# A change to a kernel

A Trainium2 kernel in raw Bass. Each change is traced through the code before it is run; then its result is given, and at the end why.

## The inputs

From the reference program:

~~~python
D_MODEL = 1024
BATCH = 1
SEQ = 256
DEPTH = 1
N_MIXERS = 2
N_ATTN_LAYERS = (DEPTH + N_MIXERS - 1) // N_MIXERS
N_FOURIER_LAYERS = DEPTH // N_MIXERS
N_DIFF_HEADS = 8
DIFF_HEAD_DIM = D_MODEL // N_DIFF_HEADS // 2
DIFF_V_DIM = 2 * DIFF_HEAD_DIM
Q_BLOCK = 128
N_FOURIER_GROUPS = 4
FOURIER_GROUP_DIM = D_MODEL // N_FOURIER_GROUPS
N_EXPERT_GROUPS = 4
EXPERTS_PER_GROUP = 4
N_EXPERTS = N_EXPERT_GROUPS * EXPERTS_PER_GROUP
EXPERT_TOP_K = 2
D_EXPERT = D_MODEL // 2
N_ADA = 6
ADA_INIT_SCALE = 0.5
EPS = 1e-6
N_ATTN_HEADS = 8
ATTN_HEAD_DIM = 64
KV_LATENT = 256
N_IDX_HEADS = 8
IDX_HEAD_DIM = 32
TOPK_MAX = 256
N_RWKV_HEADS = 8
RWKV_HEAD_DIM = 64
DECAY_LORA = 64
AAA_LORA = 64
GATE_LORA = 160
N_GROUPS = 4
EXPERTS_PER_GROUP_2 = 8
N_EXPERTS_2 = N_GROUPS * EXPERTS_PER_GROUP_2
D_EXPERT_2 = 512
TOP_K_EXPERTS = 2
NORM_EPS = 1e-6
GN_EPS = 64e-5
ATTN_W = N_ATTN_HEADS * ATTN_HEAD_DIM
RWKV_W = N_RWKV_HEADS * RWKV_HEAD_DIM
IDX_Q_W = N_IDX_HEADS * IDX_HEAD_DIM
def setup_inputs(seed=0):
    out = dict(first_inputs(seed))
    for name, value in second_inputs(seed + 1).items():
        if name != "x":
            out[name + "_2"] = value
    return out
def setup_inputs(seed=0):
    import zlib
    import numpy as np
    out = dict(_drawn_inputs(seed))
    spreads = {}
    factors = {'norm_mix': 6.666,
     'norm_ffn': 4.158,
     'attn_lam_q1': 3.155,
     'attn_lam_k1': 102.712,
     'attn_lam_q2': 6.639,
     'attn_lam_k2': 8.0,
     'attn_subln': 4.716,
     'router_group_b': 8.0,
     'router_expert_b': 7.964,
     'mix_norm_g_2': 4.313,
     'kv_norm_g_2': 28.621,
     'q_norm_g_2': 30.375,
     'k_norm_g_2': 32.938,
     'rwkv_w2_2': 5.41,
     'rwkv_a0_2': 7.459,
     'rwkv_k_k_2': 200.0,
     'rwkv_k_a_2': 8.0,
     'rwkv_ln_w_2': 200.0,
     'rwkv_ln_b_2': 197.439,
     'moe_norm_g_2': 14.388,
     'router_expert_bias_2': 32.474,
     'rwkv_w0_2': 2.686}
    for name, (base, spread) in spreads.items():
        noise = np.random.default_rng([zlib.crc32(name.encode()), seed]).standard_normal(out[name].shape)
        drawn = base * np.exp(spread * noise) if base else spread * noise
        out[name] = __import__('jax').numpy.asarray(drawn.astype(out[name].dtype))
    for name, factor in factors.items():
        out[name] = (out[name] * factor).astype(out[name].dtype)
    return out
~~~

## The kernel

This version passes the check below. Parts that the changes do not touch are left out, as marked.

~~~python
import math
from contextlib import ExitStack
import numpy as np
import concourse.bass as bass
from concourse import mybir
F32 = mybir.dt.float32
I32 = mybir.dt.int32
ALU = mybir.AluOpType
ACT = mybir.ActivationFunctionType
X = mybir.AxisListType.X
P = 128
S = 256
D = 1024
NT = S // P
KC = D // P
# ... lines 16 to 32 left out
def build(nc, inp, out, debug=None, until=99):
    ctx = ExitStack()
    with ctx:
# ... lines 36 to 38 left out
        def sem(name):
            if name not in sems:
                sems[name] = nc.alloc_semaphore(name)
            return sems[name]
# ... lines 43 to 71 left out
        before = sb("before", P)
# ... lines 73 to 90 left out
        ps = [ctx.enter_context(nc.psum_tensor(f"ps{i}", [P, 512], F32)) for i in range(8)]
        x3 = x_sb[:, :].rearrange("p (t d) -> p t d", t=NT)
        xn3 = xn_sb[:, :].rearrange("p (t d) -> p t d", t=NT)
        hT = hT_sb[:, :].rearrange("p (c s) -> p c s", c=KC)
        g_b = gate_rows[:, :].rearrange("p (g d) -> p g d", g=2)
        def cell(i, kc=8, w=512):
            return ring[:, i * CELL:i * CELL + kc * w].rearrange("p (c n) -> p c n", c=kc)
# ... lines 98 to 278 left out
        def hT_args(n, c):
            m = 2 * (n % 2) * KC
            o = (c % 2) * S
            return hT[:, c, :], ps[4 + c // 2][:, o:o + S], modc[:, m + c:m + c + 1], modc[:, m + KC + c:m + KC + c + 1]
# ... lines 283 to 314 left out
        def router_tensor(pe, k, ne):
# ... lines 316 to 318 left out
            for c in range(KC):
                hT_wait(pe, 2 * k + 1, c)
                j = c % tiles
                last = pe.matmul(ps[0][j * w:(j + 1) * w, 0:S], rw[:, c, :], hT[:, c, :], start=(c < tiles), stop=(c >= KC - tiles))
# ... lines 323 to 331 left out
        def load_attn(sp, cells):
            for i in cells:
                sp.dma_start(cell(i), w_cols(inp["attn_w_in"][0], i * 512, (i + 1) * 512)).then_inc(
# ... lines 335 to 337 left out
        def expert_cell(i):
            return cell(i) if i % 3 < 2 else cell(i, 4, 1024)
# ... lines 340 to 422 left out
            rms_vector(v, 0, 1, xn3)
            v.wait_ge(sem("colsA_psum"), 1)
            v_step(v.tensor_copy(colsA[:, 0:nA], ps[0][:, 0:nA]))
        H = 8
        U = H * NT
        qkT = tmp[:, :].rearrange("p (w h s) -> p w h s", w=2, h=H)
        v3 = xn3
        sub08 = qk_cols[:, 0:1]
        LAM_INIT = 0.8 - 0.6 * math.exp(0.0)
        sS = acc[:, 0:1536].rearrange("p (b n) -> p b n", b=3)
        aT = acc[:, 1536:2048].rearrange("p (b n) -> p b n", b=2)
        o_heads = side[:, 6144:8192]
        o3 = o_heads.rearrange("p (t d) -> p t d", t=NT)
        dist = (pos_t[:, 0:S], mask_t[:, 0:S])
        st_a = gate_t[:, 0:256]
        ADA_STEPS = (0, 2, 2, 0, 3, 3, 3, 2, 1)
        ada_at = [8 + sum(ADA_STEPS[:h]) for h in range(H + 2)]
        def fill_modc(v, count, vec_scale, vec_shift, ps_shift, ps_scale, norm_col, ada_shift, ada_scale):
            def shaped(a):
                return a.rearrange("p (j c) -> p j c", j=2) if len(ps_shift.shape) == 3 else a
            shift, scale = modc[:, vec_shift:vec_shift + KC], modc[:, vec_scale:vec_scale + KC]
            v_step(v.tensor_tensor(shaped(shift), ps_shift, shaped(ada_shift), ALU.add))
            v_step(v.tensor_tensor(shaped(scale), ps_scale, shaped(ada_scale), ALU.add))
            v.scalar_tensor_tensor(scale, scale, 1.0, norm_col, ALU.add, ALU.mult).then_inc(sem("modc_ready"), 1)
            v.wait_ge(sem("modc_ready"), count)
        def per_head(at, hs):
            return st_a[:, at:at + U].rearrange("p (t h) -> p t h", t=NT)[:, :, hs]
        def head_root(act, n, hs):
            act.wait_ge(sem("o_ms"), n + 1)
            act.activation(per_head(208, hs), per_head(224, hs), ACT.Sqrt).then_inc(sem("o_root"), 1)
        def norm_heads(v, n, hs):
            v.wait_ge(sem("o_sq"), U if n else U - 2)
            v.tensor_scalar(per_head(224, hs), per_head(128, hs), 1.0 / P, EPS, ALU.mult, ALU.add).then_inc(sem("o_ms"), 1)
            v.wait_ge(sem("o_root"), n + 1)
            v_step(v.reciprocal(per_head(240, hs), per_head(208, hs)))
            og = o_heads.rearrange("p (t h d) -> p t h d", t=NT, d=P)
            for t in range(NT):
                o_, r_ = og[:, t, hs, :], per_head(240, hs)[:, t, :]
                ins = v.tensor_tensor(o_, o_, r_.unsqueeze(2).broadcast_to((P, o_.shape[1], P)), ALU.mult)
            ins.then_inc(sem("o_normed"), 1)
        def gate_add(v, i, bank0):
            v.wait_ge(sem("gb_loaded"), 32)
            v.wait_ge(sem("g_psum"), i + 1)
            for n in range(2):
                a = g_b[:, i, n * 512:(n + 1) * 512]
                ins = v.tensor_tensor(a, ps[bank0 + n][:, :], a, ALU.add)
            ins.then_inc(sem("g_out"), 1)
        if True:
            def attention_sync(sp):
                load_ada(sp, range(8, 12))
                for i in (4, 5):
                    sp.wait_ge(sem(f"ada_used{i}"), 1)
                load_attn(sp, (1,))
                for i in (6, 7):
                    sp.wait_ge(sem(f"ada_used{i}"), 1)
                load_attn(sp, (3, 5))
                for i, m in enumerate((2, 5)):
                    sp.dma_start(g_b[:, i, :], inp["ada_b"][0:1, m * D:(m + 1) * D].broadcast_to((P, D))).then_inc(
                        sem("gb_loaded"), 16)
                load_ada(sp, range(12, 24))
                sp.wait_ge(sem("v_psum"), H // 2)
                sp.dma_start(cell(4), w_cols(inp["attn_w_out"][0], 0, 512)).then_inc(sem("wo1_loaded0"), 16)
                load_expert(sp, 0, (0, 2))
                sp.wait_ge(sem("v_psum"), H)
                sp.dma_start(cell(5), w_cols(inp["attn_w_out"][0], 512, 1024)).then_inc(sem("wo1_loaded1"), 16)
                load_expert(sp, 0, (1, 3))
            def attention_pool(pool):
                for t in range(NT):
                    last = pool.iota(dist[t], pattern=[[-1, S]], base=t * P, channel_multiplier=1,
                                     allow_small_or_imprecise_dtypes=True)
                    last.then_inc(sem("dist"), 1)
            def attention_tensor(pe):
                def project_qk(h, w, half):
                    if half == 0:
                        if h % 4 == 0:
                            pe.wait_ge(sem(f"m1_loaded{2 * w + h // 4}"), 16)
                        if h and w == 0:
                            pe.wait_ge(sem("qk_out"), h)
                    for c in range(4 * half, 4 * half + 4):
                        last = pe.matmul(ps[6][:, w * S:(w + 1) * S], cell(2 * w + h // 4)[:, c, (h % 4) * P:(h % 4 + 1) * P],
# ... lines 503 to 519 stand in the diff
                    if t == 0:
                        pe.wait_ge(sem("qk_out"), h + 1)
                    if u >= 2:
                        pe.wait_ge(sem("att_biased"), u - 1)
                    for w in range(2):
                        last = pe.matmul(ps[2 * (u % 2) + w][:, 0:S], qkT[w * 64:(w + 1) * 64, 0, h, t * P:(t + 1) * P],
                                         qkT[w * 64:(w + 1) * 64, 1, h, :], start=True, stop=True)
                    last.then_inc(sem("att_scores"), 1)
                def turn(u):
                    pe.wait_ge(sem("att_a"), u + 1)
                    if u:
                        pe.wait_ge(sem("att_aT"), u)
                    for k in range(2):
                        last = pe.transpose(ps[4][:, k * P:(k + 1) * P], sS[:, u % 3, k * P:(k + 1) * P], ident[:, :])
                    last.then_inc(sem("att_aT_psum"), 1)
# ... lines 535 to 541 stand in the diff
                        last = pe.matmul(ps[5][:, 0:P], aT[:, u % 2, k * P:(k + 1) * P],
                                         v3[:, k, h * P:(h + 1) * P], start=(k == 0), stop=(k == 1))
                    last.then_inc(sem("att_av"), 1)
                hT_wait(pe, 0)
                def rows_b():
                    pe.wait_ge(sem("rowsB_loaded"), 16 * N_ROWS_B)
                    pe.transpose(ps[5][:, 0:P], rowsB, ident[:, :]).then_inc(sem("colsB_psum"), 1)
                for h in range(H):
                    a, b = 2 * h - 2, 2 * h - 1
                    if h < H:
                        project_qk(h, 0, 0)
                    if h:
                        scores(a)
                    if h < H:
                        project_qk(h, 0, 1)
# ... lines 557 to 572 stand in the diff
                        rows_b()
                scores(U - 2)
                scores(U - 1)
                vec_ready(pe, 2)
                pe.wait_ge(sem("qk_out"), H)
                pe.wait_ge(sem("v_out"), H)
                ada_rows(pe, 2, 6, "g_psum")
                vec_ready(pe, 4)
                pe.wait_ge(sem("att_biased"), U - 1)
                ada_columns(pe, (3,), ps[1][:, 0:KC], "modc_psum", perm=True)
                turn(U - 2)
                ada_columns(pe, (4,), ps[1][:, KC:2 * KC], "modc_psum", perm=True)
                turn(U - 1)
                av(U - 2)
                av(U - 1)
            def attention_scalar(act):
                hT_scalar(act, 0)
                def exponentials(u):
                    act.wait_ge(sem("att_max"), u + 1)
                    for w in range(2):
                        x = sS[:, u % 3, w * S:(w + 1) * S]
                        act.activation(x, x, ACT.Exp, bias=st_a[:, 4 * u + w:4 * u + w + 1], scale=0.125,
                                       accum_out=st_a[:, 4 * u + 2 + w:4 * u + 3 + w]).then_inc(sem("att_exp"), 1)
                def take_turned(u):
                    act.wait_ge(sem("att_aT_psum"), u + 1)
                    act.activation(aT[:, u % 2, :], ps[4][:, 0:S], ACT.Copy).then_inc(sem("att_aT"), 1)
                def square(u):
                    h, t = u // NT, u % NT
                    act.wait_ge(sem("att_o"), u + 1)
                    if u:
                        act.wait_ge(sem("o_sq"), u)
                    act.activation(unused[:, :], o3[:, t, h * P:(h + 1) * P], ACT.Square,
                                   accum_out=st_a[:, 128 + t * H + h:129 + t * H + h]).then_inc(sem("o_sq"), 1)
                for h in range(H + 1):
                    a, b = 2 * h - 2, 2 * h - 1
                    if h == 1:
                        act.wait_ge(sem("lam_sums"), 1)
                        act.activation(lam[:, 2:4], lam[:, 0:2], ACT.Exp).then_inc(sem("lam_exp"), 1)
                    if h:
                        exponentials(a)
                        exponentials(b)
                    if h == H:
                        load_sqrt(act, 0)
                    if h >= 2:
                        square(a - 2)
                        square(b - 2)
                    if h == H:
                        head_root(act, 0, slice(0, H - 1))
                    if h < H:
                        act.wait_ge(sem("qk_psum"), h + 1)
                        act.activation(qkT[:, :, h, :], ps[6][:, :].rearrange("p (w s) -> p w s", w=2), ACT.Copy).then_inc(
                            sem("qk_out"), 1)
                    if h:
                        take_turned(a)
# ... lines 627 to 633 stand in the diff
                head_root(act, 1, slice(H - 1, H))
            def attention_vector(v):
                v.wait_ge(sem("modc_psum"), FIRST_COLS)
                turned = ps[3][:, :].rearrange("p (c j r) -> p j c r", c=4, j=4)[:, :, :, 0]
                fill_modc(v, 1, 0, KC, turned[:, 0:2, :], turned[:, 2:4, :],
                          colA("norm_mix", 0, KC), colA("ada_b", 0, KC), colA("ada_b", KC, KC))
                hT_vector(v, 0)
                v.wait_ge(sem("lam_loaded"), 64)
                for i in range(2):
                    v_step(v.tensor_tensor(lam_in[:, 2 * i, :], lam_in[:, 2 * i, :], lam_in[:, 2 * i + 1, :], ALU.mult))
                    ins = v.tensor_reduce(lam[:, i:i + 1], lam_in[:, 2 * i, :], X, ALU.add)
                ins.then_inc(sem("lam_sums"), 1)
                def lam_final():
                    v.wait_ge(sem("lam_exp"), 1)
                    v_step(v.tensor_tensor(lam[:, 4:5], lam[:, 2:3], lam[:, 3:4], ALU.subtract))
                    v_step(v.tensor_scalar(lam[:, 5:6], lam[:, 4:5], -1.0, -LAM_INIT, ALU.mult, ALU.add))
                def cols_b():
                    v.wait_ge(sem("colsB_psum"), 1)
                    v.tensor_copy(colsB[:, :], ps[5][:, 0:P]).then_inc(sem("colsB_done"), 1)
                    v.wait_ge(sem("colsB_done"), 1)
                    v_step(v.tensor_scalar(sub08, colB("attn_subln"), 1.0 - LAM_INIT, None, ALU.mult))
                v.wait_ge(sem("dist"), 2)
                for t in range(NT):
                    ins = v.scalar_tensor_tensor(dist[t], dist[t], -1.0, dist[t], ALU.mult, ALU.max)
                v_step(ins)
                def first(u):
                    h, t = u // NT, u % NT
                    v.wait_ge(sem("att_scores"), u + 1)
                    if u >= 3:
                        v.wait_ge(sem("att_aT_psum"), u - 2)
                    for w in range(2):
                        ins = v.scalar_tensor_tensor(sS[:, u % 3, w * S:(w + 1) * S], dist[t], -8.0 * 2.0 ** -(h + 1),
                                                     ps[2 * (u % 2) + w][:, 0:S], ALU.mult, ALU.add)
                    ins.then_inc(sem("att_biased"), 1)
                    v.wait_ge(sem("att_biased"), u + 1)
                    v_step(v.tensor_reduce(st_a[:, 192 + 2 * (u % 2):194 + 2 * (u % 2)],
                                           sS[:, u % 3, :].rearrange("p (w s) -> p w s", w=2), X, ALU.max))
                    v.tensor_scalar(st_a[:, 4 * u:4 * u + 2], st_a[:, 192 + 2 * (u % 2):194 + 2 * (u % 2)], -0.125, None,
                                    ALU.mult).then_inc(sem("att_max"), 1)
                def second(u):
                    v.wait_ge(sem("att_exp"), 2 * u + 2)
                    r = st_a[:, 64 + 4 * u:64 + 4 * u + 2]
                    x = sS[:, u % 3, :]
                    v_step(v.reciprocal(r, st_a[:, 4 * u + 2:4 * u + 4]))
                    v.tensor_scalar(r[:, 1:2], r[:, 1:2], lam[:, 5:6], None, ALU.mult)
                    v_step(v.tensor_scalar(x[:, 0:S], x[:, 0:S], r[:, 0:1], None, ALU.mult))
                    v.scalar_tensor_tensor(x[:, 0:S], x[:, S:2 * S], r[:, 1:2], x[:, 0:S],
                                           ALU.mult, ALU.add).then_inc(sem("att_a"), 1)
                def third(u):
                    h, t = u // NT, u % NT
                    v.wait_ge(sem("att_av"), u + 1)
                    v.tensor_copy(o3[:, t, h * P:(h + 1) * P], ps[5][:, 0:P]).then_inc(sem("att_o"), 1)
                for h in range(H + 1):
                    a, b = 2 * h - 2, 2 * h - 1
                    todo = [(i, k) for i in range(ada_at[h], ada_at[h + 1]) for k in range(2)]
                    def fill(n):
                        for _ in range(min(n, len(todo))):
                            ada_op(v, *todo.pop(0))
                    if h == 0:
                        cols_b()
                    if h:
                        first(a)
                        if h < H:
                            fill(1)
                        first(b)
                        if h == 1:
                            lam_final()
                        second(a)
                        second(b)
                        if h == H:
                            gate_add(v, 0, 6)
                            norm_heads(v, 0, slice(0, H - 1))
                        fill(2)
                        third(a)
                        fill(2)
                        third(b)
                    fill(2 * 3)
        NG = 4
        def clear_router(pool, k, ne):
            pool.memset(router_w(ne), 0.0).then_inc(sem("router_clear"), 1)
# ... lines 714 to 722 left out
        oT = hT
# ... lines 724 to 743 left out
        def output_tensor(pe):
# ... lines 745 to 759 left out
            for g in range(4):
# ... lines 761 to 765 left out
                for i, c in enumerate(OT_ORDER):
# ... lines 767 to 769 left out
                    last = pe.matmul(ps[g][:, :], oT[:, c, t * P:(t + 1) * P], cell(4 + n)[:, c, :],
# ... lines 771 to 816 left out
        def load_group(sp, quad, g, experts=(0, 4)):
            j, half = g % 6 // 2, g % 2
            if j < 2 and not opening(quad):
                two = MOE[1][j][bass.ds(4 * quad + 2 * half, 2), :, :].rearrange("e (p c) n -> p e (c n)", p=P)
# ... lines 821 to 825 left out
            o = half * 2048
# ... lines 827 to 965 left out
        def experts_quads(afterwards):
# ... lines 967 to 1001 left out
            def quads_tensor(pe):
                def gather(half):
                    for c in range(4 * half, 4 * half + 4):
                        for t in range(NT):
                            last = pe.matmul((gate_ps, up_ps)[half][:, (c % 4) * P:(c % 4 + 1) * P],
# ... lines 1007 to 1011 left out
                def project_pairs(i, g0, bank, gathered=None):
                    w = [group(g0 + e // 2)[:, e % 2 * CELL:(e % 2 + 1) * CELL].rearrange("p (c n) -> p c n", c=KC) for e in range(4)]
                    for half in range(2):
                        group_ready(i, g0 + half)
# ... lines 1016 to 1023 left out
                def project(i, g0, bank, gathered=None):
                    if g0 // 6 or not opening(i):
                        return project_pairs(i, g0, bank, gathered)
                    for half in range(2):
                        if gathered is not None:
                            pe.wait_ge(sem("q_gat_done"), gathered + half + 1)
                        group_ready(i, g0 + half)
                        w = group(g0 + half).rearrange("p (e c n) -> p e c n", e=4, c=4)
                        for c in range(4 * half, 4 * half + 4):
# ... lines 1033 to 1110 left out
            def quads_scalar(act):
                def take(half, count):
                    act.wait_ge(sem("q_gat_psum"), count)
                    for c in range(4 * half, 4 * half + 4):
                        last = act.activation(xg[:, c, :], (gate_ps, up_ps)[half][:, (c % 4) * P:(c % 4 + 1) * P],
# ... lines 1116 to 1262 left out
        def experts(k, ne, sides, afterwards):
# ... lines 1264 to 1331 left out
            def pairs_tensor(pe):
                def gather(half):
                    for c in range(4 * half, 4 * half + 4):
                        for t in range(NT):
                            last = pe.matmul((gate_ps, up_ps)[half][:, (c % 4) * P:(c % 4 + 1) * P],
# ... lines 1337 to 1413 left out
            def pairs_scalar(act):
                def take(half, count):
                    act.wait_ge(sem("gat_psum" + n), count)
                    for c in range(4 * half, 4 * half + 4):
                        last = act.activation(xg[:, c, :], (gate_ps, up_ps)[half][:, (c % 4) * P:(c % 4 + 1) * P],
# ... lines 1419 to 1561 left out
        def shifted_product(pe, m, halves=(0, 1)):
# ... lines 1563 to 1570 left out
            for c in range(4 * halves[0], 4 * halves[-1] + 4):
                last = pe.matmul(ps[SHIFT_BANKS[m]][0:n, 0:S], p2(i)[:, c, o:o + n], hT[:, c, :], start=(c == 0), stop=(c == KC - 1))
# ... lines 1573 to 1616 left out
        def p2(i, kc=8, w=512):
            return cell(i % MIX_CELLS, kc, w)
# ... lines 1619 to 1636 left out
        kv_up = cell(5)[:, 0:4, :].rearrange("p (c m) n -> p c (m n)", c=2)
# ... lines 1638 to 1641 left out
        if True:
# ... lines 1643 to 1691 left out
            def project_tensor(pe):
# ... lines 1693 to 1696 left out
                for t in range(NT):
                    if t == 0:
                        p2_ready(pe, 0)
                    for c in range(KC):
                        last = pe.matmul(ps[t][:, :], hT[:, c, t * P:(t + 1) * P], p2(0)[:, c, :], start=(c == 0), stop=(c == KC - 1))
# ... lines 1702 to 1704 left out
                for t in range(NT):
                    for c in range(KC):
                        last = pe.matmul(ps[2][:, t * S:(t + 1) * S], hT[:, c, t * P:(t + 1) * P], p2(1)[:, c, 0:S],
                                         start=(c == 0), stop=(c == KC - 1))
                last.then_inc(sem("pj_psum"), 1)
                for j in range(2):
                    for c in range(KC):
                        last = pe.matmul(ps[3][:, j * S:(j + 1) * S], p2(1)[:, c, S + j * P:S + (j + 1) * P], hT[:, c, :],
# ... lines 1713 to 1715 left out
                for c in range(KC):
                    last = pe.matmul(ps[4][:, 0:S], krep[:, c, :], hT[:, c, :], start=(c == 0), stop=(c == KC - 1))
                for t in range(NT):
                    for c in range(KC):
                        last = pe.matmul(ps[4][:, S + t * 8:S + (t + 1) * 8], hT[:, c, t * P:(t + 1) * P], wi_w[:, c, :],
# ... lines 1721 to 2039 left out
        if True:
# ... lines 2041 to 2044 left out
            def prepare_tensor(pe):
# ... lines 2046 to 2075 left out
                for m in range(4):
                    for c in range(KC):
                        last = pe.matmul(ps[2 + m // 2][:, (m % 2) * S:(m % 2 + 1) * S], p2(GATE0)[:, c, m * P:(m + 1) * P],
                                         hT[:, c, :], start=(c == 0), stop=(c == KC - 1))
# ... lines 2080 to 2200 left out
        branch_w = [cell(i, 4, 1024) for i in range(2)]
        if True:
# ... lines 2203 to 2248 left out
            def recur_tensor(pe):
                gate_count = [0]
                def gate_product():
# ... lines 2252 to 2258 left out
                    for c in range(KC):
                        last = pe.matmul(gate_bank(i)[:, 0:S], p2(GATE0 + m // 4)[:, c, (m % 4) * P:(m % 4 + 1) * P],
                                         hT[:, c, :], start=(c == 0), stop=(c == KC - 1))
# ... lines 2262 to 2457 left out
        out_w = [cell(2), side[:, CELL:2 * CELL].rearrange("p (c n) -> p c n", c=KC)]
# ... lines 2459 to 2790 left out
~~~

## The check

Each version is built for the chip and then run in the instruction-level simulator with its race detector on. The run must end, and the outputs must be finite and agree with the reference within bounds. A version can fail by a data race, a semaphore race, a deadlock, NaN or inf, wrong values, a read of memory that it has not written, or a refusal by the build. The simulator fills memory that was never written with NaN and refuses most reads of bytes that still belong to an earlier tile.

## Change 1, to the kernel above

~~~diff
--- before.py
+++ after.py
@@ -503,17 +503,18 @@
                                          hT[:, c, :], start=(c == 0), stop=(c == KC - 1))
                     if half and w:
                         last.then_inc(sem("qk_psum"), 1)
-                def project_v(h, t):
-                    if t == 0:
+                def project_v(h, half):
+                    j, t = h // 2, h % 2
+                    if t == 0 and half == 0:
                         if h % 4 == 0:
                             pe.wait_ge(sem(f"m1_loaded{4 + h // 4}"), 16)
-                        if h:
-                            pe.wait_ge(sem("v_out"), h)
-                    for c in range(KC):
-                        last = pe.matmul(ps[7][:, t * P:(t + 1) * P], hT[:, c, t * P:(t + 1) * P],
-                                         cell(4 + h // 4)[:, c, (h % 4) * P:(h % 4 + 1) * P],
+                    if half == 0 and j:
+                        pe.wait_ge(sem("v_out"), h - 1)
+                    for c in range(4 * half, 4 * half + 4):
+                        last = pe.matmul(ps[7][:, t * S:(t + 1) * S], hT[:, c, t * P:(t + 1) * P],
+                                         cell(4 + j // 2)[:, c, j % 2 * S:(j % 2 + 1) * S],
                                          start=(c == 0), stop=(c == KC - 1))
-                    if t:
+                    if half:
                         last.then_inc(sem("v_psum"), 1)
                 def scores(u):
                     h, t = u // NT, u % NT
@@ -535,7 +536,7 @@
                 def av(u):
                     h = u // NT
                     pe.wait_ge(sem("att_aT"), u + 1)
-                    pe.wait_ge(sem("v_out"), h + 1)
+                    pe.wait_ge(sem("v_out"), 2 * (h // 2) + 2)
                     if u:
                         pe.wait_ge(sem("att_o"), u)
                     for k in range(2):
@@ -557,16 +558,19 @@
                     if h:
                         scores(b)
                     project_qk(h, 1, 0)
+                    if h % 2:
+                        project_v(h, 0)
                     project_qk(h, 1, 1)
                     if h:
                         turn(a)
-                    project_v(h, 0)
+                    project_v(h, h % 2)
                     if h:
                         turn(b)
                         if h == 1:
                             pe.wait_ge(sem("colsB_done"), 1)
                         av(a)
-                    project_v(h, 1)
+                    if h % 2 == 0:
+                        project_v(h, 1)
                     if h:
                         av(b)
                     else:
@@ -627,7 +631,7 @@
                         take_turned(b)
                     if h < H:
                         act.wait_ge(sem("v_psum"), h + 1)
-                        act.activation(v3[:, :, h * P:(h + 1) * P], ps[7][:, 0:S].rearrange("p (t d) -> p t d", t=NT),
+                        act.activation(v3[:, h % 2, h // 2 * S:(h // 2 + 1) * S], ps[7][:, h % 2 * S:(h % 2 + 1) * S],
                                        ACT.Copy).then_inc(sem("v_out"), 1)
                 square(U - 2)
                 square(U - 1)
~~~

### Trace

1. The diff, hunk by hunk.
 - `project_v(h, t)` becomes `project_v(h, half)`, with `j, t = h // 2, h % 2`. The output moves from `ps[7][:, t*P:(t+1)*P]` to `ps[7][:, t*S:(t+1)*S]`, the weights become 256 columns of `cell(4 + j // 2)`, and the wait `v_out >= h` becomes `v_out >= h - 1`, only when `half == 0 and j`.
 - `av` waits for `v_out >= 2 * (h // 2) + 2`.
 - In the PE loop, odd `h` issues half 0 between the two `project_qk(h, 1, ...)` calls and half 1 after `turn(a)`. Even `h` keeps both in the old places.
 - ScalarE copies `ps[7][:, h%2*S:(h%2+1)*S]` into `v3[:, h%2, h//2*S:(h//2+1)*S]`.

2. Shapes and coverage. At h=0, columns 0:256 of `cell(4)` with token tile 0 go to ps[7] columns 0:256. At h=1, the same weights with token tile 1 go to ps[7] 256:512. At h=3, j=1, `cell(4)` columns 256:512. At h=7, j=3, `cell(5)` columns 256:512, token tile 1. The copy is [128,256] on both sides and writes v3 tile 1, columns 768:1024. The eight trips cover both tiles and all 1024 columns once. The output width is 256 fp32 in one bank, within the 512 limit.

3. Does each group get both halves in order? For h=0 the calls are `project_v(0, 0)`, then `project_v(0, 1)`. For h=1 they are `project_v(1, 0)` early, then `project_v(1, h % 2)` = half 1, and the last call is skipped. Chunk c=0 starts, c=7 stops, and `v_psum` rises once per trip. Matmuls placed between the halves go to banks 6, 4, 5 and 0 to 3, so no other group's start clears ps[7] midway. Accumulation holds.

4. Weight loads and reuse. `m1_loaded4` is waited at h=0 and `m1_loaded5` at h=4, each at half 0, and `h // 4` equals `j // 2`. The sync engine overwrites cell(4) after `v_psum >= 4`: trips 0..3 are the users of cell(4), all complete at that value. It overwrites cell(5) after 8, likewise. `project_qk(3, 1, 1)` still precedes the increment at h=3, so the expert loads gated there keep their order.

5. Can the larger wait in `av` hang? At h=1, `av(0)` needs `v_out >= 2`. PE has already issued `project_v(1, 1)` and `turn(1)`. ScalarE in trip 1 runs exponentials, the qk copy, `take_turned(0)`, `take_turned(1)`, then the V copy; each has its producer ahead of `av(0)`. At h=2, `av(2)` is head 1 and needs 2. At h=3, `av(4)` is head 2 and needs 4, with `project_v(3, 1)` already issued. At h=7, `av(12)` needs 8, likewise; the tail needs 8 as well. VectorE's `third(0)` follows `av(0)` and none of the listed ScalarE steps of trip 1 needs it. No cycle.

6. Are the bytes that `av` reads written? Head 2 uses v3 columns 256:384 for k=0 and k=1. These come from trips h=2 and h=3, increments 3 and 4, and the wait is 4. For odd head 3 the wait is again 4. v3 aliases xn; PE passes `hT_wait(pe, 0)` before any V product. The body of that helper is left out, but its place before the loop is unchanged.

7. Reuse of the same bytes in ps[7]. h=2 rewrites columns 0:256, read by copy 1, and waits for `v_out >= 1`. h=3 rewrites 256:512, read by copy 2, and waits for 2. h=7 waits for 6, whose copy is trip 5. At byte level every overwrite follows its reader.

8. Is the bank also guarded? The Trainium skill's PSUM page says TensorE writing and ScalarE reading one bank × quadrant together collide even at disjoint columns, and that the guard must be by bank. Both halves of ps[7] are one 2 KiB bank (512 fp32) on all four quadrants. The old `v_out >= h` kept PE out until the previous copy ended; the new wait lags one copy.

9. Even trips. At h=2, `project_v(2, 0)` follows `turn(2)`, which waits for `att_a >= 3`. That needs `second(2)`, which waits for the exponentials of unit 2. ScalarE issues those after the V copy of trip 1, and the skill calls its queue strict FIFO. At h=6 the chain is the same through unit 10. So the previous V copy is ordered before the write by the exponentials, without `v_out`.

10. Odd trips. At h=1, j=0, so there is no `v_out` wait. PE passes `qk_out >= 1` in `project_qk(1, 0, 0)` and in `scores(0)`; `scores(1)` adds nothing, then, after `project_qk(1, 1, 0)`, `project_v(1, 0)` writes ps[7] 256:512. ScalarE's trip 0 increments `qk_out` before its V copy of ps[7] 0:256. Nothing PE waited on comes after that copy.

11. A middle odd trip, h=3. Waits passed: `qk_out >= 3`, `att_biased >= 3` and `>= 4`, `v_out >= 2`. The copy that may be in flight is trip 2's, increment 3. `att_biased` 4 is `first(3)`, `qk_out` 3 precedes the copy, and the last `av(3)` waits for `att_aT >= 4`, which ScalarE also issues before the copy. At h=7, `v_out >= 6` leaves copy 7 free in the same way. So at h = 1, 3, 5, 7 a PE write and a ScalarE read of bank 7 are unordered.

12. Would they overlap in time? The copy can start once `v_psum` rises, while PE still has at least eight qk chunks and two score units to issue, so an actual overlap is unlikely on a typical schedule. A checker of ordering by bank reports it regardless; one by bytes or by coincidence in time would not. Elsewhere the printed attention code reuses ps[4], ps[5] and ps[6] only after the whole bank's reader, although spare columns remain in ps[4] and ps[5].

13. End of the phase: `ada_rows(pe, 2, 6, ...)` still follows `v_out >= H`, so banks 6 and 7 are free of V copies by then.

14. Weighing. Values, coverage, loads and progress all hold. The one fault is the unordered access to bank 7 in odd trips, first at h=1 between `project_v(1, 0)` and the copy of trip 0. The forecast is a race report for the PSUM bank; the remaining doubt is whether disjoint columns of a bank are compared.

Verdict before the run: it fails with a data race (chance of passing: 42 in 100).

### Result

The version failed with a data race.

~~~text
PsumBankConflict: PSUM bank conflict (core 0): PE WRITE(ps7) and the earlier Activation READ(ps7) both use PSUM bank 7, partitions 0-31, and nothing orders them: the earlier instruction is Activation instruction #12 and engine PE is only synchronized with Activation instructions through #11.
Prior Instruction I-1467 : ACT Activation wait:S[v_psum]>=1 out=[dt.float32@xn_sb_set:[[2048, 128], [1, 256]]] in=[dt.float32@ps7_set:[[512, 128], [1, 256]], 0, 1, 0] func=ActivationFunctionType.Copy  update:S[v_out]++1
Current Instruction I-503 :  PE Matmult out=[dt.float32@ps7_set+256:[[512, 128], [1, 256]]] in=[dt.float32@ring_set+16384:[[24576, 128], [1, 256]], dt.float32@hT_sb_set+128:[[2048, 128], [1, 128]]] start_tensor_calc=True stop_tensor_calc=False tile_size=(128, 128) tile_position=(0, 0) 
~~~

## Trying a fix

Step 10 found it. I-503, writing `ps7_set+256` with `start_tensor_calc=True`, is `project_v(1, 0)`; I-1467, making `v_out` 1, is the trip-0 copy, Activation instruction #12. PE is ordered only through #11. A wait for `v_out >= h` before every half 0 also covers step 11.

~~~diff
--- before.py
+++ after.py
@@ -509,6 +509,6 @@
                         if h % 4 == 0:
                             pe.wait_ge(sem(f"m1_loaded{4 + h // 4}"), 16)
-                    if half == 0 and j:
-                        pe.wait_ge(sem("v_out"), h - 1)
+                    if half == 0 and h:
+                        pe.wait_ge(sem("v_out"), h)
                     for c in range(4 * half, 4 * half + 4):
                         last = pe.matmul(ps[7][:, t * S:(t + 1) * S], hT[:, c, t * P:(t + 1) * P],
~~~

Each trip's first write to bank 7 now follows the previous trip's copy. The new risk is a deadlock in odd trips, where the wait precedes `project_qk(h, 1, 1)`. Copy `h - 1` needs only that trip's products, exponentials and `turn` calls, all issued earlier, so no cycle appears. Even trips wait after `turn(a)`, as the original did. What remains is a later fault that this one hid, possibly involving left-out lines; a pass is likely. Chance of passing: 90 in 100.

The patched version passed the check.

The pass confirms that the wait in the odd trips orders bank 7 and hangs nothing; it was not run on a chip. This cures the fault. It gives up the overlap of odd first halves with the previous copy; even trips were ordered already, so by step 9 `if half == 0 and h % 2:` should do, a form that was not run. "needs only that trip's products, exponentials and `turn` calls" is false: from trip 2 `square` also waits for `att_o`, which follows the previous trip's `av`, and trip 1 waits for `lam_sums`. PE issues that `av` earlier too, so the conclusion stands. VectorE's part of the chain also runs `ada_op`, whose body is left out, so for that part only the run shows that nothing hangs.

## Why change 1 failed

The deciding rule is in the Trainium skill's PSUM page: two engines must be ordered per bank and quadrant, not per byte. Before the change two things kept it: the wait for `v_out >= h`, and the place of every `project_v` behind `turn(a)`, so behind exponentials that follow the previous copy. On a chip, overlapping accesses raise `PSUM_COLLISION` and corrupt reads; whether these overlap in time was not run.

The trace in hindsight. The forecast was right, by the right cause: steps 8, 10 and 11 decide it and hold. Step 3 is false in "banks 6, 4, 5 and 0 to 3": between two halves PE touches banks 6 and 4 in odd trips, 4 and 5 in even trips from h=2, and none of 0 to 3, because both score units come before the first half. Its conclusion stands. Steps 12 and 14 left open whether disjoint columns are compared; the message settles that they are. Steps 4, 6 and 13 lean partly on helpers that are left out; the patched version's pass contradicts none of them.

To carry over. When a PSUM bank is split into column halves so that a reuse wait can lag by one, check every write by one engine against the other engine's unfinished read anywhere in that bank on the same quadrants, including the first trip where the new condition drops the wait and any write moved ahead of a wait that ordered it by the way.
